# A change to a kernel

A Trainium2 kernel in raw Bass. Each change is traced through the code before it is run; then its result is given, and at the end why.

## The inputs

From the reference program:

~~~python
D_MODEL = 1024
BATCH = 1
SEQ = 128
DEPTH = 2
DEC_BATCH = 1
DEC_SEQ = 128
PAST_LEN = 128
GRID_W = 64
BR_WIDTH = 512
N_BRANCH = 3
RET_HEADS = 4
RET_DK = BR_WIDTH // RET_HEADS
RET_DV = BR_WIDTH // RET_HEADS
RET_CHUNK = 128
NA_HEADS = 4
NA_HD = BR_WIDTH // NA_HEADS
NA_ROWS = 8
NA_COLS = 16
NA_QBLOCK = 16
NA_KBLOCK = 32
CTX_QBLOCK = 128
HG_HEADS = 4
HG_DK = BR_WIDTH // HG_HEADS
HG_DV = BR_WIDTH // HG_HEADS
HG_CHUNK = 32
ROPE_BASE = 10000.0
D_FF = 2816
N_EXPERTS = 8
TOP_K = 2
N_DENSE = (DEPTH + 1) // 2
N_MOE = DEPTH // 2
N_MOD = 6
EPS = 1e-6
F_MIN = 1e-30
NEG_INF = -1e30
D_IN = 12 * BR_WIDTH + N_BRANCH * D_MODEL
SPLITS = [BR_WIDTH * i for i in range(1, 13)]
F32 = jnp.float32
kernel_name = 'hybrid_prefix_diffusion_trunk_step'
_drawn_inputs = setup_inputs
def setup_inputs(seed: int = 0) -> dict:
    key = jax.random.key(seed)
    ks = jax.random.split(key, 24)
    D, W = D_MODEL, BR_WIDTH
    def n(k, shape, s):
        return s * jax.random.normal(k, shape, F32)
    hh = jnp.arange(RET_HEADS, dtype=F32)
    gamma_logit = jnp.log1p(-(2.0 ** (-5.0 - hh))) + (5.0 + hh) * jnp.log(2.0)
    return {
        'x_prompt': n(ks[0], (BATCH, SEQ, D), 1.0),
        'x_sample': n(ks[1], (DEC_BATCH, DEC_SEQ, D), 1.0),
        'c': n(ks[2], (DEC_BATCH, D), 1.0),
        'cache_na_k': n(ks[3], (DEC_BATCH, DEPTH, PAST_LEN, NA_HEADS, NA_HD), 1.0),
        'cache_na_v': n(ks[4], (DEC_BATCH, DEPTH, PAST_LEN, NA_HEADS, NA_HD), 1.0),
        'state_ret': n(ks[5], (DEC_BATCH, DEPTH, 2, RET_HEADS, RET_DK, RET_DV), 1.0),
        'state_hgrn': n(ks[6], (DEC_BATCH, DEPTH, 2, HG_HEADS, HG_DK, HG_DV), 0.5),
        'c_ctx': n(ks[7], (D,), 1.0),
        'w_mod': n(ks[8], (DEPTH, D, N_MOD * D), 0.5 * D ** -0.5),
        'b_mod': n(ks[9], (DEPTH, N_MOD * D), 0.02),
        'norm_g': 1.0 + n(ks[10], (DEPTH, 4, D), 0.02),
        'w_in': n(ks[11], (DEPTH, D, D_IN), D ** -0.5),
        'ret_decay': gamma_logit + n(ks[12], (DEPTH, 2, RET_HEADS), 0.1),
        'na_rpb': n(ks[13], (DEPTH, NA_HEADS, 2 * NA_ROWS - 1, 2 * NA_COLS - 1), 0.1),
        'hg_lb': n(ks[14], (DEPTH, 2, HG_HEADS * HG_DK), 0.1),
        'hg_norm': 1.0 + n(ks[15], (DEPTH, HG_HEADS * HG_DV), 0.02),
        'w_br': n(ks[16], (DEPTH, N_BRANCH, W, D), W ** -0.5),
        'w_o': n(ks[17], (DEPTH, D, D), D ** -0.5),
        'w_ffn_gu': n(ks[18], (N_DENSE, D, 2 * D_FF), D ** -0.5),
        'w_ffn_down': n(ks[19], (N_DENSE, D_FF, D), D_FF ** -0.5),
        'w_router': n(ks[20], (N_MOE, D, N_EXPERTS), D ** -0.5),
        'w_exp_gu': n(ks[21], (N_MOE, N_EXPERTS, D, 2 * D_FF), D ** -0.5),
        'w_exp_down': n(ks[22], (N_MOE, N_EXPERTS, D_FF, D), D_FF ** -0.5),
    }
def setup_inputs(seed=0):
    import zlib
    import numpy as np
    out = dict(_drawn_inputs(seed))
    spreads = {}
    factors = {}
    for name, (base, spread) in spreads.items():
        noise = np.random.default_rng([zlib.crc32(name.encode()), seed]).standard_normal(out[name].shape)
        drawn = base * np.exp(spread * noise) if base else spread * noise
        out[name] = jnp.asarray(drawn.astype(out[name].dtype))
    for name, factor in factors.items():
        out[name] = (out[name] * factor).astype(out[name].dtype)
    return out
~~~

## The kernel

This version passes the check below. Parts that the changes do not touch are left out, as marked.

~~~python
from contextlib import ExitStack
import numpy as np
import concourse.bass as bass
from concourse import mybir
F32 = mybir.dt.float32
R32 = mybir.dt.float32r
I32 = mybir.dt.int32
U32 = mybir.dt.uint32
ALU = mybir.AluOpType
ACT = mybir.ActivationFunctionType
AX_X = mybir.AxisListType.X
P = 128
D = 1024
KD = D // P
# ... lines 15 to 18 left out
E = 8
# ... lines 20 to 27 left out
SLAB = KD * 2 * FS + 2 * D
# ... lines 29 to 31 left out
PIECES = 2 * KD + 3
REST = 3
LAST_PIECES = 3
PAIR = 2 * NFS
CONST_W = {"ident": P, "cos": HD, "sin": HD, "above": P, "below": P, "mask_above": P, "mask_below": P,
           "ramp_up": P, "ramp_down": P, "window": P, "iota": 2 * P, "half": 2, "age": 2, "before": P, "ones": P}
# ... lines 38 to 52 left out
MOD_ORDER = [key for group in MOD_GROUPS for key in group]
# ... lines 54 to 72 left out
    uses, before, at, plan = [0] * SLOTS, [None] * SLOTS, 0, {}
# ... lines 74 to 85 left out
def program(nc, x, c_t, b_mod_t, norm_t, lb_t, decay, hgn, rpb, cache_kt, cache_v, s_ret, s_hg, router, consts, levels,
# ... lines 87 to 89 left out
    with ExitStack() as ctx:
# ... lines 91 to 102 left out
        h_both = sb("h_both", 4 * D, R32).rearrange("p (v g k t) -> p v g k t", v=2, g=2, k=KD)
        h_hi, h_lo = h_both[:, 0], h_both[:, 1]
# ... lines 105 to 108 left out
        h32 = wide.rearrange(gkt, g=2, k=KD)
# ... lines 110 to 113 left out
        w_hi = [w_hi0, w_hi1, w_hi2]
# ... lines 115 to 118 left out
        (gate,), (pick_r, pickT_r, _) = shared([("gate", 2 * D)], [("pick", 2 * 2 * P), ("pickT", 4 * 2 * P), ("gate_rest", W)])
# ... lines 120 to 123 left out
        (u,), (_, act_hi, act_lo, hr_hi, hr_lo, eo_hi, eo_lo) = shared(
# ... lines 125 to 148 left out
        odd_hi, odd_lo = (v.rearrange(gkt, g=2, k=KD) for v in (odd_hi, odd_lo))
        br = br_.rearrange("p (b g c) -> p b g c", b=2, g=2)
        pick = pick_r.rearrange("p (e g m) -> p e g m", e=2, g=2)
# ... lines 152 to 159 left out
        rout_w = sb("rout_w", KD * E).rearrange("p (k e) -> p k e", k=KD)
        cond = sb("cond", KD * 2).rearrange("p (k g) -> p k g", k=KD)
        bm = sb("bm", L * NMOD).rearrange("p (l n) -> p l n", l=L)
        ng = sb("ng", L * 4 * KD).rearrange("p (l n k) -> p l n k", l=L, n=4)
        modc = sb("modc", NMOD * 2).rearrange("p (m k g) -> p m k g", m=6, k=KD)
        cond_pad = sb("cond_pad", KD * (COND_PAD + MOD_STRIP)).rearrange("p (k c) -> p k c", k=KD)
# ... lines 166 to 187 left out
        rl = sb("rl", 2 * E).rearrange("p (g e) -> p g e", g=2)
        rmax = sb("rmax", 2 * 8).rearrange("p (g e) -> p g e", g=2)
        ridx = sb("ridx", 2 * 8, U32).rearrange("p (g e) -> p g e", g=2)
# ... lines 191 to 193 left out
        sel = sb("sel", 2 * E).rearrange("p (g e) -> p g e", g=2)
        place = sb("place", 2 * E).rearrange("p (g e) -> p g e", g=2)
        gslot = sb("gslot", E + 1)
        most_f = sb("most_f", 1)
        most = sb("most", 1, I32)
        r1 = sb("r1", 2 * E).rearrange("p (g e) -> p g e", g=2)
        ps = ctx.enter_context(nc.psum_tensor("ps", [P, 8, 512], F32))
        def con_(name):
            return con[:, CONST_AT[name]:CONST_AT[name] + CONST_W[name]]
        ident = con_("ident")
# ... lines 204 to 221 left out
        dve_step = sem("dve_step")
# ... lines 223 to 335 left out
        place_done = sem("place_done")
# ... lines 337 to 342 left out
        rcopy_ready = sem("router_read")
# ... lines 344 to 379 left out
        def mix_used(l, m):
            key, half, _, count = mix_unit(l, m)
# ... lines 382 to 384 left out
        def part_hi(p, n):
            if p == 2 and n in (NFS - 1, LAST):
                return hr_hi.rearrange("p g c -> p (g c)") if n < NFS else w_hi[0]
            return w_hi[p]
# ... lines 389 to 397 left out
        def piece_count(pair, c):
            return PIECES * pair + c
        ALL_PIECES = piece_count(E // 2 - 1, LAST_PIECES)
        def pieces_of(pair):
            return PIECES if pair < E // 2 - 1 else LAST_PIECES
        def pieces_before(s):
            pair, c = s // PAIR, s % PAIR
            return min(piece_count(pair, min(c - (c > REST), PIECES)), ALL_PIECES)
        def piece_at(s):
            pair, c = s // PAIR, s % PAIR
            c = None if c == REST else c - (c > REST)
            return (pair, c) if c is not None and c < pieces_of(pair) else None
        def tokens(e):
            return (odd_hi, odd_lo) if (e // 2) % 2 else (h_hi, h_lo)
# ... lines 412 to 416 left out
        def _(sp):
            source = {"win": w_in, "br": w_br, "wo": w_o, "ffn": w_ff}
            def load(key):
                s, _, before = plan[key]
# ... lines 421 to 490 left out
        def _(pool):
# ... lines 492 to 494 left out
            def power(out, in_, done, n):
                pool.tensor_tensor(out, in_, con_("half")[:, 0:1].broadcast_to([P, n]), ALU.pow).then_inc(done, 1)
# ... lines 497 to 550 left out
        def _(act):
            A = nc.scalar.activation
            chain = [0]
            def pair(v):
                return v.rearrange("p (b c) -> p b c", b=2)
            def link(ins):
                chain[0] += 1
                ins.then_inc(act_step, 1)
                act.wait_ge(act_step, chain[0])
# ... lines 560 to 567 left out
            link(A(lgw[:, 0, :], lgw[:, 0, :], ACT.Exp, scale=-1.0))
            A(lgw[:, 0, :], lgw[:, 0, :], ACT.Ln, bias=con_("ones")[:, 0:1]).then_inc(gate_exp, 1)
# ... lines 570 to 595 left out
            def read_gates(l, n, g):
                act.wait_ge(gb_done, sum_at(l, n, g))
                bank = gate_bank(l, n, g)
                A(pair(gate_copy(l, n, g)), ps[:, bank:bank + 2, :], ACT.Copy).then_inc(gb_read, 1)
# ... lines 600 to 655 left out
            def input_hi(l, n, groups=(0, 1)):
                for g in groups:
                    for half, read in ((0, ht_act), (1, ht_dve)):
                        act.wait_ge(read, rows_at(l, n, g))
                        blocks = slice(4 * half, 4 * half + 4)
                        A(h_hi[:, g, blocks], h32[:, g, blocks], ACT.Copy).then_inc(h_hi_ready, 1)
            def mix_split(l, m):
# ... lines 663 to 665 left out
                s, u, _ = plan[key]
# ... lines 667 to 712 left out
            def merged_hi(l, g):
                act.wait_ge(mt_done, 2 * l + g + 1)
                A(h_hi[:, g].rearrange("p (b k) t -> p b (k t)", b=2), ps[:, 4 + 2 * g:6 + 2 * g, :], ACT.Copy).then_inc(mt_hi, 1)
# ... lines 716 to 721 left out
            def rows_out_hi(e):
# ... lines 723 to 729 left out
                A(pair(eo_hi[:, e % 2]), ps[:, 4:6, :], ACT.Copy, scale=gslot[:, e:e + 1]).then_inc(eo_hi_ready, 1)
            def read_piece(pair, c):
                act.wait_ge(piece_done, piece_count(pair, c) + 1)
                out = ps[:, TURN, FS:2 * FS]
                if c < 2:
                    ins = A(pickT[:, (2 * pair + c) % 4].rearrange("p g m -> p (g m)"), out, ACT.Copy)
                elif c == 2:
                    for e in range(2):
                        at = e * E + 2 * pair + e
                        ins = A(gslot[:, 2 * pair + e:2 * pair + e + 1], out[:, at:at + 1], ACT.Copy)
                else:
                    k, v = (c - 3) // 2, (c - 3) % 2
                    ins = A(tokens(2 * pair + 2)[v][:, :, k, :], out.rearrange("p (e m) -> p e m", e=2), ACT.Copy)
# ... lines 743 to 775 left out
            def overflow():
                act.wait_ge(place_ready, 1)
                n = act.value_load(most[0:1, 0:1])
                with act.If(n > P):
                    with act.Fori(0, E) as e:
# ... lines 781 to 783 left out
                        A(gslot[:, E:E + 1], ps[:, GU, bass.ds(e, 1)], ACT.Copy).then_inc(piece_read, 1)
# ... lines 785 to 789 left out
                        for i in range(NFS):
# ... lines 791 to 793 left out
                            for p in range(NPART):
                                ins = A(w_hi[p], ring[0][:, p * UNIT:(p + 1) * UNIT], ACT.Copy)
# ... lines 796 to 801 left out
                        A(pair(eo_hi[:, 0]), ps[:, 4:6, :], ACT.Copy, scale=gslot[:, E:E + 1]).then_inc(eo_hi_ready, 1)
                    act.wait_ge(sum_done, E + 1)
            def decay_tables(l):
# ... lines 805 to 807 left out
                for d in range(2):
                    for h in range(H):
                        A(ratt[:, d, h, :], con_(("above", "below")[d]), ACT.Exp, scale=lg[:, l, d, h:h + 1])
                        ins = A(q_dec[:, d, h, :], con_(("ramp_up", "ramp_down")[d]), ACT.Exp,
# ... lines 812 to 918 left out
        def _(pe):
            mm = nc.tensor.matmul
            def modulate(q, group, banks, first):
                i = q - MOD_FROM[group]
                if q < SLOTS:
                    s, u, _ = plan[("mod",) + MOD_ORDER[q]]
                    pe.wait_ge(slab_in[s], 16 * (u + 1))
                    w = ring[s][:, 0:KD * 512]
# ... lines 927 to 929 left out
                w = w.rearrange("p (k c) -> p k c", k=KD)
                width = 512 // len(banks)
                at = COND_PAD - 2 * i
                for half in range(2):
                    for b, bank in enumerate(banks):
                        for strip in range(4):
                            k = 4 * half + strip
                            ins = mm(ps[strip * MOD_STRIP:(strip + 1) * MOD_STRIP, bank, first:first + width],
# ... lines 938 to 942 left out
            def turn_mod(group, bank, first):
# ... lines 944 to 948 left out
                for c in range(4):
                    at = first + c * MOD_STRIP
                    ins = mm(ps[:, bank, at:at + MOD_STRIP], mod_rows[:, c * P:(c + 1) * P], strips, start=True, stop=True)
# ... lines 952 to 960 left out
            def product(out, a_hi, a_lo, b_hi, b_lo, start, stop):
                mm(out, a_hi, b_lo, start=start, stop=False, skip_group_check=True)
                mm(out, a_lo, b_hi, start=False, stop=False, skip_group_check=True)
                return mm(out, a_hi, b_hi, start=False, stop=stop, skip_group_check=True)
# ... lines 965 to 970 left out
            def by_pass(out, a, g, first, hi, lo, hi_made, lo_made, a_made, start, stop):
# ... lines 972 to 974 left out
                for k in range(4):
                    mm(out, a_hi[:, g, first + k, :], hi[:, k, :], start=start and k == 0, stop=False, skip_group_check=True)
                pe.wait_ge(*lo_made)
                for k in range(4):
                    mm(out, a_hi[:, g, first + k, :], lo[:, k, :], start=False, stop=False, skip_group_check=True)
                pe.wait_ge(*a_made[1])
                for k in range(4):
                    ins = mm(out, a_lo[:, g, first + k, :], hi[:, k, :], start=False, stop=stop and k == 3, skip_group_check=True)
# ... lines 983 to 985 left out
            def first_panel(l):
                pe.wait_ge(mod_ready, l + 1)
                for g in range(2):
# ... lines 989 to 991 left out
                    for half in range(2):
                        key, _, hi, count = mix_unit(l, half)
                        lo = ring_lo[plan[key][0]][:, half * UNIT:(half + 1) * UNIT]
                        hi, lo = (v.rearrange("p (k c) -> p k c", k=4) for v in (hi, lo))
                        ins = by_pass(ps[:, g, :], (h_hi, h_lo), g, 4 * half, hi, lo, (mix_hi, count + 1), mix_lo_made(l, half),
# ... lines 997 to 999 left out
            def panel(l, j):
# ... lines 1001 to 1004 left out
                for half in range(2):
# ... lines 1006 to 1008 left out
                    for g in range(2):
                        for k in range(4):
                            ins = product(ps[:, 2 * (j % 2) + g, :], h_hi[:, g, 4 * half + k, :], h_lo[:, g, 4 * half + k, :],
# ... lines 1012 to 1039 left out
            def level(l, v):
# ... lines 1041 to 1046 left out
                for u in range(8):
                    ins = mm(ps[:, 6 + u // 4, (u % 4) * P:(u % 4 + 1) * P], k_lev[:, u * P:(u + 1) * P],
# ... lines 1049 to 1081 left out
            def turn_merged(l, g):
# ... lines 1083 to 1087 left out
                for k in range(KD):
# ... lines 1089 to 1091 left out
            def output(l, g, half):
# ... lines 1093 to 1096 left out
                for part in range(2):
                    hi, lo = unit(l, STEP["wo", half], part, 4)
                    for k in range(4):
                        ins = product(ps[:, 2 * g + half, :], h_hi[:, g, 4 * part + k, :], h_lo[:, g, 4 * part + k, :],
# ... lines 1101 to 1122 left out
            def gate_rows(m, g, bank):
                for k in range(KD):
# ... lines 1125 to 1139 left out
            def gate_up_tile(n, rows, bank, t, p):
# ... lines 1141 to 1146 left out
                a_hi, a_lo = (h_hi, h_lo) if n < NFS else tokens((n - NFS) // NFS)
# ... lines 1148 to 1187 left out
            def ffn():
                steps = len(MOD_GROUPS[FFN_GROUP])
                for i in range(NFS):
# ... lines 1191 to 1195 left out
                    if i == 0:
                        for t in range(2):
                            if t:
                                turn_rows(0, 2, (1,))
                            for p, done in ((0, gua_done), (1, gu_done)):
                                hi, lo = (v.rearrange("p (k c) -> p k c", k=4)
                                          for v in (w_hi[p], ring_lo[slab_slot(0)][:, p * UNIT:(p + 1) * UNIT]))
                                ins = by_pass(ps[:, 4 + t, :], (h_hi, h_lo), t, 4 * p, hi, lo, (hi_ready[p], 1), (lo_ready[p], 1),
# ... lines 1204 to 1232 left out
            def gather(out, b, k):
                for v, rows in enumerate((hr_hi, hr_lo)):
                    for g in range(2):
                        ins = mm(out[:, v * P:(v + 1) * P], rows[:, g, k * P:(k + 1) * P], pick[:, b, g, :], start=(g == 0), stop=(g == 1))
                return ins
            def gather_pair(out, k, v):
                for g in range(2):
                    ins = mm(out, (hr_hi, hr_lo)[v][:, g, k * P:(k + 1) * P], pick[:, :, g, :], start=(g == 0), stop=(g == 1))
                return ins
            def first_gather(k, v, g):
                return mm(ps[:, gather_bank(k), v * 2 * P:(v + 1) * 2 * P], (hr_hi, hr_lo)[v][:, g, k * P:(k + 1) * P],
                          pick[:, :, g, :], start=(v == 0 and g == 0), stop=(v == 1 and g == 1), skip_group_check=True)
            def router_scores(g):
                pe.wait_ge(ht_dve, rows_at(1, 2, g))
                pe.wait_ge(ht_act, rows_at(1, 2, g))
                for k in range(KD):
                    ins = mm(ps[:, 0, g * E:(g + 1) * E], h32[:, g, k, :], rout_w[:, k, :], start=(k == 0), stop=(k == KD - 1))
                ins.then_inc(rlog_done, 1)
            def turn_back(g):
                for half, read in ((0, ht_act), (1, ht_dve)):
                    pe.wait_ge(read, rows_at(1, 2, g))
                    for k in range(4):
                        ins = nc.tensor.transpose(ps[:, 4 + half, k * P:(k + 1) * P], h32[:, g, 4 * half + k, :], ident)
                    ins.then_inc(back_done, 1)
            def places(g):
                pe.wait_ge(sel_ready, g + 1)
# ... lines 1259 to 1268 stand in the diff
                return ins
            def slot_gates(out, b):
                for g in range(2):
                    ins = mm(out, pick.bitcast(F32)[:, b, g, :], rgate[:, g, :], start=(g == 0), stop=(g == 1))
                return ins
            def piece(pair, c, s):
                if s:
                    pe.wait_ge(actT_ready, turn(NFS + s - 1))
                out = ps[:, TURN, FS:2 * FS]
                if c < 2:
                    ins = turn_pick(out, c)
                elif c == 2:
                    pe.wait_ge(place_ready, 1)
                    for e in range(2):
                        ins = slot_gates(out[:, e * E:(e + 1) * E], e)
                else:
                    pe.wait_ge(pick_ready, pair + 3)
                    ins = gather_pair(out, (c - 3) // 2, (c - 3) % 2)
                ins.then_inc(piece_done, 1)
            def scatter(b, at, first, last, groups=(0, 1)):
                for g in groups:
                    for half in range(2):
                        for v, rows in enumerate((eo_hi, eo_lo)):
                            ins = mm(ps[:, 2 * g + half, :], pickT[:, at, g, :], rows[:, b, half * 512:(half + 1) * 512],
# ... lines 1293 to 1298 left out
                return scatter(e % 2, e % 4, e == 0, e == E - 1, groups)
            def add_last():
                pe.wait_ge(piece_read, ALL_PIECES)
                for g, done in ((0, first_sum), (1, sum_done)):
                    for half in range(2):
                        if g == 0:
                            pe.wait_ge(eo_hi_ready, E + half)
                            pe.wait_ge(eo_lo_ready, E + half)
                        for v, rows in enumerate((eo_hi, eo_lo)):
                            ins = mm(ps[:, 2 * g + half, :], pickT[:, (E - 1) % 4, g, :], rows[:, (E - 1) % 2, columns(half)],
                                     start=False, stop=v == 1, skip_group_check=True)
                    ins.then_inc(done, 1)
            def experts():
                pe.wait_ge(pick_ready, 2)
                for v, made in ((0, rows_hi), (1, rows_lo)):
                    pe.wait_ge(made, 3)
                    for k in range(4):
                        ins = first_gather(k, v, 1)
                ins.then_inc(first_gathered, 1)
# ... lines 1318 to 1324 stand in the diff
                ins.then_inc(first_gathered, 1)
                pe.wait_ge(first_read_act, 1)
                pe.wait_ge(first_read_dve, 1)
                for s in range(NFS * E + 1):
                    n, e, i = NFS + s, s // NFS, s % NFS
                    if s:
                        pe.wait_ge(piece_read, pieces_before(s))
                        turn_act(n - 1, 1, TURN)
                    if s == NFS * E:
                        add_expert(E - 2)
                        pe.wait_ge(acth_ready, turn(LAST))
                        pe.wait_ge(actT_ready, turn(LAST))
                        pe.wait_ge(piece_read, ALL_PIECES)
                        gate_rows(5, 0, GU).then_inc(gb_done, 1)
                    if s < NFS * E:
                        gate_up(n, (e % 2,), GU)
                        if s < NFS * E and piece_at(s):
                            piece(*piece_at(s), s)
                    if s:
# ... lines 1344 to 1352 left out
            def overflow():
                pe.wait_ge(place_ready, 1)
                n = pe.value_load(most[0:1, 0:1])
                with pe.If(n > P):
                    pe.wait_ge(gb_read, sum_at(1, 3, 1))
                    with pe.Fori(0, E) as e:
# ... lines 1359 to 1363 left out
                        for k in range(KD):
# ... lines 1365 to 1367 left out
                        for i in range(NFS):
                            parts = [(w_hi[p], ring_lo[0][:, p * UNIT:(p + 1) * UNIT]) for p in range(NPART)]
                            pe.wait_ge(lo_ready[2], base + (i + 1))
                            for p in range(2):
                                hi, lo = (v.rearrange("p (k c) -> p k c", k=4) for v in parts[p])
                                for k in range(4):
                                    ins = product(ps[:, GU, :], h_hi[:, 0, 4 * p + k, :], h_lo[:, 0, 4 * p + k, :], hi[:, k, :],
# ... lines 1375 to 1390 left out
            def pieces(l, j):
                if j in (1, 2, 5, 6, 8, 9, 10):
                    turn_panel(l, (1, 2, 5, 6, 8, 9, 10).index(j))
                if j == 3:
                    pe.wait_ge(t_read_dve, 5 * l + 2)
                    for g in range(2):
                        for h in range(H):
                            ins = mm(ps[:, 6 + g, h * P:(h + 1) * P], rkT[:, g, h, :], rqT[:, g, h, :], start=True, stop=True)
                    ins.then_inc(ratt_done, 1)
                if j == 4:
# ... lines 1401 to 1404 left out
                    for g in range(2):
                        for h in range(H):
                            out = ps[:, 6 + g, h * HD:(h + 1) * HD]
                            ins = mm(out, ratt[:, g, h, :], rv_hi[:, g, h * HD:(h + 1) * HD], start=True, stop=(g == 0))
                            if g:
                                mm(out, qdec[:, 0, h, :], state0[:, 0, h, :], start=False, stop=False)
                                ins = mm(out, qdec[:, 1, h, :], state0[:, 1, h, :], start=False, stop=True)
                    ins.then_inc(ro_done, 1)
                if j == 6:
                    pe.wait_ge(mod_read, l + 1)
                    pe.wait_ge(kdec_ready, l + 1)
                    for d in range(2):
                        for h in range(H):
                            ins = mm(ps[:, 4 + d, h * HD:(h + 1) * HD], kdec[:, d, h * HD:(h + 1) * HD],
                                     rv_hi[:, 0, h * HD:(h + 1) * HD], start=True, stop=True)
                    ins.then_inc(rst_done, 1)
                if j == 7:
# ... lines 1422 to 1424 left out
                    for s, keys in ((0, nkT[:, 1]), (1, ckT)):
                        for h in range(H):
                            ins = mm(ps[:, 4 + s, h * P:(h + 1) * P], nqT[:, 1, h, :], keys[:, h, :], start=True, stop=True)
                    ins.then_inc(na1_done, 1)
                if j == 8:
                    pe.wait_ge(na1_read, l + 1)
                    for h in range(H):
                        ins = mm(ps[:, 4, h * P:(h + 1) * P], nqT[:, 0, h, :], nkT[:, 0, h, :], start=True, stop=True)
# ... lines 1433 to 1446 left out
                if j == 11:
                    pe.wait_ge(pt0_read, l + 1)
                    for h in range(H):
                        hc = slice(h * HD, (h + 1) * HD)
                        mm(ps[:, 4, hc], pT0[:, h, :], nv[:, 0, hc], start=True, stop=True)
                    for h in range(H):
                        hc = slice(h * HD, (h + 1) * HD)
                        mm(ps[:, 5, hc], pT1[:, 0, h, :], nv[:, 1, hc], start=True, stop=False)
                        ins = mm(ps[:, 5, hc], pT1[:, 1, h, :], cv[:, hc], start=False, stop=True)
# ... lines 1456 to 1471 left out
            def recurrence_out(l):
# ... lines 1473 to 1475 left out
                for g in range(2):
                    for h in range(H):
                        hc = slice(h * HD, (h + 1) * HD)
                        u = 4 * g + h
                        ins = mm(ps[:, 6 + g, hc], hatt[:, u * P:(u + 1) * P], rv_hi[:, g, hc], start=True, stop=(g == 0))
                        if g:
                            mm(ps[:, 7, hc], q_lev[:, hc], state0[:, 0, h, :], start=False, stop=False)
                            ins = mm(ps[:, 7, hc], q_lev[:, W + h * HD:W + (h + 1) * HD], state0[:, 1, h, :],
# ... lines 1484 to 1492 left out
                for d in range(2):
                    for h in range(H):
                        hc = slice(h * HD, (h + 1) * HD)
                        ins = mm(ps[:, 4 + d, hc], q_lev[:, d * W + h * HD:d * W + (h + 1) * HD], rv_hi[:, 0, hc],
# ... lines 1497 to 1502 left out
                modulate(q, 0, (0,), 0)
                if q == 2:
                    turn_rows(0, 0)
            turn_mod(0, 2, 0)
            for l in range(L):
                first_panel(l)
                for j in range(NWIN):
                    if j:
                        panel(l, j)
                    pieces(l, j)
                    if (j > 0 or l == 0) and j < len(MOD_GROUPS[MIX_GROUP[l]]):
                        modulate(MOD_FROM[MIX_GROUP[l]] + j, MIX_GROUP[l], (5,), 0)
                    if j in BR_AFTER and j < NWIN - 1:
                        project(l, BR_AFTER[j])
                        level(l, 3 if j == 13 else 6)
                tail(l)
                if l == 0:
                    ffn()
# ... lines 1521 to 1530 stand in the diff
                    pe.wait_ge(rows_lo, 2)
# ... lines 1532 to 1540 stand in the diff
        def _(dve):
            V = nc.vector
            chain = [0]
            def link(ins):
                chain[0] += 1
                ins.then_inc(dve_step, 1)
                dve.wait_ge(dve_step, chain[0])
            def own(ins, s, value):
                ins.then_inc(s, 1)
                dve.wait_ge(s, value)
            V.memset(cond_pad, 0.0).then_inc(pad_ready, 1)
            dve.wait_ge(s_const, 16 * 5)
            dve.wait_ge(s_tables, 16)
            V.tensor_reduce(strips, ident.rearrange("p (s r) -> p r s", s=4), AX_X, ALU.add).then_inc(strips_ready, 1)
            link(V.tensor_tensor(lbw[:, 0, :], lbr[:, 0, :], lbr[:, 1, :], ALU.max))
            V.tensor_tensor(lbw[:, 1, :], lbr[:, 0, :], lbw[:, 0, :], ALU.subtract)
            V.tensor_tensor(lbw[:, 2, :], lbr[:, 1, :], lbw[:, 0, :], ALU.subtract).then_inc(gate_in, 1)
            dve.wait_ge(gate_exp, 1)
            link(V.tensor_tensor(lbw[:, 3, :], lbw[:, 1, :], lbw[:, 2, :], ALU.add))
            link(V.reciprocal(lbw[:, 4, :], lbw[:, 3, :]))
            link(V.tensor_tensor(lbw[:, 1:3, :], lbw[:, 1:3, :], lbw[:, 4, :].unsqueeze(1).broadcast_to([P, 2, 8]), ALU.mult))
            V.tensor_tensor(lb[:, 0, :], lbw[:, 1, :], lbw[:, 1, :], ALU.subtract)
            link(V.tensor_tensor(lbw[:, 5, :], lbw[:, 1, :], lbw[:, 2, :], ALU.add))
            link(V.tensor_tensor(lb[:, 1, :], lbw[:, 5, :], lbw[:, 1, :], ALU.subtract))
            V.tensor_scalar(olb, lb, -1.0, 1.0, ALU.mult, ALU.add)
# ... lines 1566 to 1568 left out
            own(V.scalar_tensor_tensor(lgf, dec, 0.0, lgw[:, 0, :], ALU.min, ALU.subtract), lg_ready, 1)
            for d in range(2):
                ins = V.tensor_scalar(kd[:, :, d, :], lg[:, :, d, :], con_("age")[:, d:d + 1], None, ALU.mult)
# ... lines 1572 to 1574 left out
            def mean_square(l, n, g):
                dve.wait_ge(sq_ready, norm_at(l, n, g))
                V.tensor_scalar(ms[:, g:g + 1], ss[:, 2 * g:2 * g + 1], ss[:, 2 * g + 1:2 * g + 2], EPS, ALU.add, ALU.add)\
# ... lines 1578 to 1581 left out
            def turn_read(l, n, groups=(0, 1)):
                m = 0 if n == 0 else 3
                for g in groups:
                    dve.wait_ge(xt_done, rows_at(l, n, g))
                    for k in range(4, KD):
                        ins = V.tensor_scalar(h32[:, g, k, :], ps[:, 5 + 2 * g, (k - 4) * P:(k - 3) * P],
                                              modc[:, m + 1, k, g:g + 1], modc[:, m, k, g:g + 1], ALU.mult, ALU.add)
# ... lines 1589 to 1594 left out
            def modulation(l, first, end, done, value):
                blocks = slice(first * KD, end * KD)
                at = MOD_ORDER.index((l, 2 * first))
                raw = mod_raw[:, 8 * at:8 * at + 2 * KD * (end - first)]
                link(V.tensor_tensor(modc.rearrange("p m k g -> p (m k) g")[:, blocks], raw.rearrange("p (n g) -> p n g", g=2),
                                     bm[:, l, blocks].unsqueeze(2).broadcast_to([P, (end - first) * KD, 2]), ALU.add))
                for m, n in ((1, 0), (4, 2)):
                    if first <= m < end:
                        ins = V.scalar_tensor_tensor(modc[:, m], modc[:, m], 1.0,
                                                     ng[:, l, n, :].unsqueeze(2).broadcast_to([P, KD, 2]), ALU.add, ALU.mult)
                for m, n in ((2, 1), (5, 3)):
                    if first <= m < end:
                        ins = V.tensor_tensor(modc[:, m], modc[:, m], ng[:, l, n, :].unsqueeze(2).broadcast_to([P, KD, 2]), ALU.mult)
                if done is None:
                    link(ins)
                else:
                    own(ins, done, value)
            def rotate(l, q):
# ... lines 1613 to 1618 left out
                V.tensor_tensor(rope[:, 0, :].rearrange("p (h c) -> p h c", h=H), src.rearrange("p (h c) -> p h c", h=H),
                                con_("cos").unsqueeze(1).broadcast_to([P, H, HD]), ALU.mult)
                sin = con_("sin").rearrange("p (a two f) -> p a two f", a=2, two=2)
# ... lines 1622 to 1625 left out
                link(ins)
                V.tensor_tensor(rope[:, 0, :], rope[:, 0, :], rope[:, 1, :], ALU.add).then_inc(rope_ready, 1)
# ... lines 1628 to 1630 left out
            def pair(v):
# ... lines 1632 to 1640 left out
            def retention_out(l):
# ... lines 1642 to 1644 left out
                link(ins)
                for u in range(8):
                    ins = V.bn_aggr(mv[:, u, :], bnst[:, u, :])
                link(ins)
                V.tensor_scalar(hms, mv[:, :, 1], 1e-5, None, ALU.add).then_inc(ve_ready, 1)
# ... lines 1650 to 1654 left out
                own(ins, ro_read, l + 1)
                dve.wait_ge(win_read, NWIN * l + 4)
                V.tensor_tensor(br[:, 0], br[:, 0], rg_hg, ALU.mult).then_inc(br_ready, 1)
            def logits1(l):
                dve.wait_ge(na1_done, l + 1)
                V.scalar_tensor_tensor(lg1[:, :, 0, :], ps[:, 4, :].rearrange("p (h t) -> p h t", h=H), HD ** -0.5, bias,
                                       ALU.mult, ALU.add)
                own(V.tensor_scalar(lg1[:, :, 1, :], ps[:, 5, :].rearrange("p (h t) -> p h t", h=H), HD ** -0.5, None, ALU.mult),
                    na1_read, l + 1)
                link(V.tensor_reduce(negmax[:, 4:8], lg1.rearrange("p h s t -> p h (s t)"), AX_X, ALU.max))
                V.tensor_scalar(negmax[:, 4:8], negmax[:, 4:8], -1.0, None, ALU.mult).then_inc(max1_ready, 1)
            def logits0(l):
                dve.wait_ge(na0_done, l + 1)
                own(V.tensor_scalar(lg0, ps[:, 4, :].rearrange("p (h t) -> p h t", h=H), HD ** -0.5, None, ALU.mult),
                    na0_read, l + 1)
                link(V.tensor_reduce(negmax[:, 0:4], lg0, AX_X, ALU.max))
                V.tensor_scalar(negmax[:, 0:4], negmax[:, 0:4], -1.0, None, ALU.mult).then_inc(max0_ready, 1)
            def attention_out(l):
                dve.wait_ge(p1_ready, l + 1)
                dve.wait_ge(p0_ready, l + 1)
                link(V.reciprocal(pinv, psums))
# ... lines 1676 to 1680 left out
            def forget(l, d, f, k):
                dve.wait_ge(t_read_act, 2 * l + d + 1)
                for h in range(H):
                    v = f.rearrange("p (g h t) -> p g h t", g=2, h=H)[:, :, h, :]
                    c = 4 * d + h
                    ins = V.tensor_scalar(v, v, olb[:, l, c:c + 1], lb[:, l, c:c + 1], ALU.mult, ALU.add)
                link(ins)
                link(V.tensor_scalar(f, f, F_MIN, None, ALU.max))
                link(V.tensor_scalar(k, f, -1.0, 1.0, ALU.mult, ALU.add))
# ... lines 1690 to 1692 left out
            def products(l, v):
                if v:
                    dve.wait_ge(lev_done, 8 * l + v)
                if v == NLEV:
                    V.tensor_tensor(k_lev, k_f, k_b, ALU.add).then_inc(lev_ready, 1)
# ... lines 1698 to 1708 left out
                link(V.tensor_tensor(xr, xr, sl[:, :, 0:1].broadcast_to(shape), ALU.mult))
                V.tensor_tensor(pr, pr, pl[:, :, s - 1:s].broadcast_to(shape), ALU.mult)
                link(V.tensor_tensor(sl, sl, sr[:, :, 0:1].broadcast_to(shape), ALU.mult))
# ... lines 1712 to 1725 left out
            def input_lo(l, n, groups=(0, 1)):
                for g in groups:
                    for half in range(2):
                        dve.wait_ge(h_hi_ready, input_count(l, n, g, half))
                        blocks = slice(4 * half, 4 * half + 4)
                        V.tensor_tensor(h_lo[:, g, blocks], h32[:, g, blocks], h_hi.bitcast(F32)[:, g, blocks], ALU.subtract)\
# ... lines 1732 to 1743 left out
            def gated(l, n):
# ... lines 1745 to 1747 left out
                for half in range(2):
# ... lines 1749 to 1753 left out
                    own(ins, pr_read, 6 * l + 2 * n + half + 1)
                    if n:
                        link(V.tensor_tensor(merged[:, :, cols], merged[:, :, cols], br[:, 1], ALU.add))
            def last_gated(l, g):
                dve.wait_ge(win_read, NWIN * (l + 1))
                dve.wait_ge(pr_done, 6 * l + g + 5)
                own(V.tensor_tensor(br[:, 1], ps[:, 2 * g:2 * g + 2, :], pair(gates[:, g, :]), ALU.mult),
                    pr_read, 6 * l + g + 5)
                V.tensor_tensor(pair(merged[:, g, :]), pair(merged[:, g, :]), br[:, 1], ALU.add).then_inc(merged_ready, 1)
            def merged_lo(l, g):
                dve.wait_ge(mt_hi, 2 * l + g + 1)
                V.tensor_tensor(h_lo[:, g].rearrange("p (b k) t -> p b (k t)", b=2), ps[:, 4 + 2 * g:6 + 2 * g, :],
                                h_hi.bitcast(F32)[:, g].rearrange("p (b k) t -> p b (k t)", b=2), ALU.subtract).then_inc(mt_read, 1)
# ... lines 1767 to 1776 left out
            def recurrence_out(l):
                for g in range(2):
                    dve.wait_ge(hsq_ready, 2 * l + g + 1)
                    V.tensor_scalar(hms[:, 4 * g:4 * g + 4], hss[:, 4 * g:4 * g + 4], 1.0 / HD, EPS, ALU.mult, ALU.add)\
# ... lines 1781 to 1790 left out
                    if half:
                        dve.wait_ge(gb_read, sum_at(l, n, g))
                        dve.wait_ge(*summed(l, n, g))
                    else:
                        dve.wait_ge(sq_half, sum_at(l, n, g))
                    V.tensor_tensor(xn[:, g, columns(half)], ps[:, 2 * g + half, :], gate_copy(l, n, g)[:, columns(half)], ALU.mult)\
                        .then_inc(done, 1)
            def residual(l, n, g):
                dve.wait_ge(post_read, sum_at(l, n, g))
                dve.wait_ge(rs_ready, norm_at(l, n, g))
                dve.wait_ge(post_half, sum_at(l, n, g))
                for half, done in ((0, x_half), (1, x_new)):
                    V.scalar_tensor_tensor(x_sb[:, g, columns(half)], xn[:, g, columns(half)], rs[:, g:g + 1],
                                           x_sb[:, g, columns(half)], ALU.mult, ALU.add).then_inc(done, 1)
            def split(p, n):
                dve.wait_ge(hi_ready[p], n + 1)
                part, slot = slice(p * UNIT, (p + 1) * UNIT), slab_slot(n)
                V.tensor_tensor(ring_lo[slot][:, part], ring[slot][:, part], part_hi(p, n).bitcast(F32), ALU.subtract)\
                    .then_inc(lo_ready[p], 1)
# ... lines 1810 to 1816 stand in the diff
                dve.wait_ge(mod_done, MOD_FROM[FFN_GROUP] + i + 1)
                rows, sums = mod_rows.rearrange("p (b c) -> p b c", b=2), ps[:, 6:8, FS:2 * FS]
                if i:
                    dve.wait_ge(mod_added, i)
                    ins = V.tensor_tensor(rows, rows, sums, ALU.add)
                else:
                    ins = V.tensor_copy(rows, sums)
                ins.then_inc(mod_added, 1)
            def ffn():
                for i in range(NFS - 1):
                    split(0, i + 1)
                    dve.wait_ge(sil_ready, i + 1)
                    V.tensor_tensor(act_v[:, i % 2], act_s, ps[:, 4:6, FS:2 * FS], ALU.mult).then_inc(act_ready, 1)
                    if i < len(MOD_GROUPS[FFN_GROUP]):
                        add_mod(i)
                    elif i == len(MOD_GROUPS[FFN_GROUP]):
                        link(read_mod(FFN_GROUP, 6, FS))
                        modulation(0, 5, 6, None, 0)
                        modulation(1, 0, 2, mod_ready, 2)
# ... lines 1836 to 1849 left out
            def rows_out_lo(e):
# ... lines 1851 to 1857 left out
                V.scalar_tensor_tensor(pair(eo_lo[:, e % 2]), ps[:, 4:6, :], gslot[:, e:e + 1], pair(eo_hi.bitcast(F32)[:, e % 2]),
# ... lines 1859 to 1874 left out
                        choose(s // PAIR + 1)
                    if n == LAST:
                        split(2, n)
                    dve.wait_ge(sil_ready, turn(n))
                    V.tensor_tensor(act_v[:, s % 2, 0], act_s[:, 0], ps[:, GU, FS:2 * FS], ALU.mult).then_inc(act_ready, 1)
                    if ahead:
                        split(1, n + 1)
                    dve.wait_ge(acth_ready, turn(n))
                    V.tensor_tensor(act_lo[:, 0].rearrange("p j m -> p (j m)"), ps[:, TURN, 0:FS],
                                    act_hi.bitcast(F32)[:, 0].rearrange("p j m -> p (j m)"), ALU.subtract).then_inc(actT_ready, 1)
                    if i == 0 and e:
                        rows_out_lo(e - 1)
                    if n < LAST:
                        split(2, n)
                rows_out_lo(E - 1)
            def overflow():
                n = dve.value_load(most[0:1, 0:1])
                with dve.If(n > P):
# ... lines 1893 to 1899 stand in the diff
                            for p in range(NPART):
                                part = slice(p * UNIT, (p + 1) * UNIT)
                                ins = V.tensor_tensor(ring_lo[0][:, part], ring[0][:, part], w_hi[p].bitcast(F32), ALU.subtract)
                            ins.then_inc(lo_ready[2], 1)
                            dve.wait_ge(sil_ready, base + (i + 2))
                            V.tensor_tensor(act_v[:, 0, 0], act_s[:, 0], ps[:, GU, FS:2 * FS], ALU.mult).then_inc(act_ready, 1)
                            dve.wait_ge(acth_ready, base + (i + 2))
                            V.tensor_tensor(act_lo[:, 0].rearrange("p j m -> p (j m)"), ps[:, TURN, 0:FS],
                                            act_hi.bitcast(F32)[:, 0].rearrange("p j m -> p (j m)"), ALU.subtract).then_inc(actT_ready, 1)
                        dve.wait_ge(eo_hi_ready, e + (E + 2))
                        V.scalar_tensor_tensor(pair(eo_lo[:, 0]), ps[:, 4:6, :], gslot[:, E:E + 1], pair(eo_hi.bitcast(F32)[:, 0]),
                                               ALU.mult, ALU.subtract).then_inc(eo_lo_ready, 1)
# ... lines 1912 to 1920 stand in the diff
                V.tensor_scalar(sel[:, g, :], iota8, rif[:, g, 0:1], None, ALU.is_equal)
                link(V.tensor_scalar(r1[:, g, :], iota8, rif[:, g, 1:2], None, ALU.is_equal))
                own(V.tensor_tensor(sel[:, g, :], sel[:, g, :], r1[:, g, :], ALU.add), sel_ready, g + 1)
# ... lines 1924 to 1930 stand in the diff
                V.tensor_tensor(hr_lo[:, g, columns(half)], ps[:, 4 + half, :], hr_hi.bitcast(F32)[:, g, columns(half)],
                                ALU.subtract).then_inc(rows_lo, 1)
            def routing():
                for half in range(2):
                    token_rows_lo(0, half)
                best_two(1)
                chosen(1)
# ... lines 1938 to 1945 stand in the diff
                dve.wait_ge(rexp_ready, 1)
                link(V.tensor_scalar(rw[:, :, 2:3], rw[:, :, 1:2], 1.0, None, ALU.add))
                link(V.reciprocal(rw[:, :, 3:4], rw[:, :, 2:3]))
                link(V.tensor_tensor(rw[:, :, 4:5], rw[:, :, 1:2], rw[:, :, 3:4], ALU.mult))
                for g in range(2):
                    V.tensor_scalar(rgate[:, g, :], iota8, rif[:, g, 0:1], rw[:, g, 3:4], ALU.is_equal, ALU.mult)
                    ins = V.tensor_scalar(r1[:, g, :], iota8, rif[:, g, 1:2], rw[:, g, 4:5], ALU.is_equal, ALU.mult)
                link(ins)
                own(V.tensor_tensor(rgate, rgate, r1, ALU.add), place_ready, 1)
            def decay_tables(l):
                dve.wait_ge(exps_ready, l + 1)
                for d, name in ((0, "mask_above"), (1, "mask_below")):
                    ins = V.tensor_tensor(ratt[:, d], ratt[:, d], con_(name).unsqueeze(1).broadcast_to([P, H, P]), ALU.mult)
                link(ins)
                V.tensor_tensor(decays, ratt[:, 0], ratt[:, 1], ALU.add)
                dve.wait_ge(s_bias, 16 * (l + 1))
                link(V.tensor_tensor(bias, bias, con_("window").unsqueeze(1).broadcast_to([P, H, P]), ALU.add))
            for l in range(L):
# ... lines 1964 to 1971 left out
                if l == 0:
                    rows(l, 0, 1)
                    link(read_mod(0, 2, 0))
# ... lines 1975 to 1994 left out
                turned(l, 0, pair(u1[:, 0:D]))
                rotate(l, 1)
                ahead(l, "win", 2)
                turned(l, 1, pair(u1[:, D:2 * D]))
# ... lines 1999 to 2004 left out
                turned(l, 2, pair(u2[:, 0:D]))
                own(read_mod(MIX_GROUP[l], 4, 0), mod_read, l + 1)
# ... lines 2007 to 2010 left out
                turned(l, 3, pair(u2[:, D:2 * D]))
# ... lines 2012 to 2014 left out
                turned(l, 4, pair(hq))
# ... lines 2016 to 2103 left out
def _layout(a):
# ... lines 2105 to 2115 left out
    out["c_t"] = np.stack([g("c_ctx"), g("c")[0]]).reshape(2, KD, P).transpose(2, 1, 0).reshape(P, KD, 2)
    out["b_mod_t"] = g("b_mod").reshape(L, NMOD, P).transpose(2, 0, 1)
    out["norm_t"] = g("norm_g").reshape(L, 4, KD, P).transpose(3, 0, 1, 2)
# ... lines 2119 to 2129 left out
    out["router"] = g("w_router")[0].reshape(KD, P, E).transpose(1, 0, 2)
# ... lines 2131 to 2134 left out
    out["w_mod"] = panels(g("w_mod"), 512, KD).reshape(L * NSLAB_MOD, P, KD * 512)
    out["w_in"] = panels(g("w_in"), 512, KD)
    out["w_br"] = panels(g("w_br"), D, 4)[:, :, 0]
    out["w_o"] = panels(g("w_o"), 512, KD)
    gu = np.concatenate([g("w_ffn_gu"), g("w_exp_gu")[0]])
    gu = gu.reshape(E + 1, KD, P, 2, NFS, FS).transpose(0, 4, 2, 1, 3, 5).reshape(E + 1, NFS, P, KD * 2 * FS)
# ... lines 2141 to 2144 left out
def _constants(rows):
# ... lines 2146 to 2155 left out
    parts = {
# ... lines 2157 to 2160 left out
        "window": np.where(inside, 0.0, -1e30), "iota": np.broadcast_to(np.arange(2 * P), (P, 2 * P)),
        "half": np.full((P, 2), -0.5), "age": np.concatenate([P - 1 - m, m], axis=1), "before": m < n, "ones": np.ones((P, P)),
# ... lines 2163 to 2189 left out
~~~

## The check

Each version is built for the chip and then run in the instruction-level simulator with its race detector on. The run must end, and the outputs must be finite and agree with the reference within bounds. A version can fail by a data race, a semaphore race, a deadlock, NaN or inf, wrong values, a read of memory that it has not written, or a refusal by the build. The simulator fills memory that was never written with NaN and refuses most reads of bytes that still belong to an earlier tile.

## Change 1, to the kernel above

~~~diff
--- before.py
+++ after.py
@@ -1259,10 +1259,11 @@
                 out = ps[:, 0, (2 + g) * E:(3 + g) * E]
                 ins = mm(out, con_("before"), sel[:, g, :], start=True, stop=(g == 0))
                 if g:
-                    mm(out, con_("ones"), sel[:, 0, :], start=False, stop=True)
-                    for h in range(2):
-                        ins = mm(ps[:, 0, 4 * E:5 * E], con_("ones"), sel[:, h, :], start=(h == 0), stop=(h == 1))
+                    ins = mm(out, con_("ones"), sel[:, 0, :], start=False, stop=True)
                 ins.then_inc(place_done, 1)
+            def stay_warm(n):
+                for _ in range(n):
+                    mm(ps[:, 1, :], h_hi[:, 1, 0, :], w_hi[0][:, 0:512], start=True, stop=True)
             def turn_pick(out, b):
                 for g in range(2):
                     ins = nc.tensor.transpose(out[:, g * P:(g + 1) * P], pick.bitcast(F32)[:, b, g, :], ident)
@@ -1318,7 +1319,12 @@
                 for v, made in ((0, rows_hi), (1, rows_lo)):
                     pe.wait_ge(made, 4)
                     first_gather(4, v, 1)
-                for k in range(5, KD):
+                for g in range(2):
+                    ins = mm(ps[:, 0, 4 * E:5 * E], con_("ones"), sel[:, g, :], start=(g == 0), stop=(g == 1))
+                ins.then_inc(place_done, 1)
+                for k in (6, 7, 5):
+                    if k == 5:
+                        pe.wait_ge(rcopy_ready, 1)
                     for v in range(2):
                         for g in range(2):
                             ins = first_gather(k, v, g)
@@ -1521,10 +1527,12 @@
                 else:
                     turn_back(0)
                     router_scores(0)
+                    stay_warm(10)
                     places(0)
                     turn_rows(l, 2, (1,))
                     pe.wait_ge(pick_ready, 1)
                     pe.wait_ge(rows_hi, 2)
+                    stay_warm(5)
                     for k in range(3):
                         first_gather(k, 0, 0)
                     router_scores(1)
@@ -1532,9 +1540,11 @@
                     turn_back(1)
                     for k in (3, 4):
                         first_gather(k, 0, 0)
-                    for k in range(5):
+                    for k in range(2):
                         first_gather(k, 1, 0)
                     places(1)
+                    for k in range(2, 5):
+                        first_gather(k, 1, 0)
                     experts()
                     overflow()
         @block.vector
@@ -1810,7 +1820,7 @@
             def choose(pair, groups=(0, 1)):
                 for e in range(2):
                     for g in groups:
-                        ins = V.tensor_scalar(pick[:, e, g, :], con_("iota")[:, 0:P], place[:, g, 2 * pair + e:2 * pair + e + 1], None,
+                        ins = V.tensor_scalar(pick[:, e, g, :], con_("iota")[:, 1:P + 1], place[:, g, 2 * pair + e:2 * pair + e + 1], None,
                                               ALU.is_equal)
                 ins.then_inc(pick_ready, 1)
             def add_mod(i):
@@ -1893,7 +1903,8 @@
                     with dve.Fori(0, E) as e:
                         base = e * NFS + NFS * (E + 1)
                         for g in range(2):
-                            ins = V.tensor_scalar(pick[:, 0, g, :], con_("iota")[:, P:2 * P], place[:, g, bass.ds(e, 1)], None, ALU.is_equal)
+                            ins = V.tensor_scalar(pick[:, 0, g, :], con_("iota")[:, P:2 * P], 1.0, place[:, g, bass.ds(e, 1)],
+                                                  ALU.add, ALU.is_equal)
                         ins.then_inc(pick_ready, 1)
                         for i in range(NFS):
                             dve.wait_ge(hi_ready[2], base + (i + 1))
@@ -1912,9 +1923,9 @@
                     dve.wait_ge(sum_done, E + 1)
             def best_two(g):
                 dve.wait_ge(rlog_done, g + 1)
-                own(V.tensor_copy(rl[:, g, :], ps[:, 0, g * E:(g + 1) * E]), rcopy_ready, g + 1)
-                link(V.max(rmax[:, g, :], rl[:, g, :]))
-                link(V.max_index(ridx[:, g, :], rmax[:, g, :], rl[:, g, :]))
+                scores = ps[:, 0, g * E:(g + 1) * E]
+                link(V.max(rmax[:, g, :], scores))
+                link(V.max_index(ridx[:, g, :], rmax[:, g, :], scores))
                 link(V.tensor_copy(rif[:, g, :], ridx[:, g, :]))
             def chosen(g):
                 iota8 = con_("iota")[:, 0:E]
@@ -1924,7 +1935,6 @@
             def placed(g):
                 dve.wait_ge(place_done, g + 1)
                 link(V.scalar_tensor_tensor(place[:, g, :], ps[:, 0, (2 + g) * E:(3 + g) * E], 1.0, sel[:, g, :], ALU.add, ALU.mult))
-                link(V.tensor_scalar(place[:, g, :], place[:, g, :], -1.0, None, ALU.add))
                 choose(0, (g,))
             def token_rows_lo(g, half):
                 dve.wait_ge(rows_hi, 2 * g + half + 1)
@@ -1938,8 +1948,9 @@
                 V.tensor_tensor(rw[:, :, 1:2], rmax[:, :, 1:2], rmax[:, :, 0:1], ALU.subtract).then_inc(rdiff_ready, 1)
                 token_rows_lo(1, 0)
                 placed(1)
-                link(V.tensor_reduce(most_f, ps[:, 0, 4 * E:5 * E], AX_X, ALU.max))
                 token_rows_lo(1, 1)
+                dve.wait_ge(place_done, 3)
+                own(V.tensor_reduce(most_f, ps[:, 0, 4 * E:5 * E], AX_X, ALU.max), rcopy_ready, 1)
             def route_gates():
                 iota8 = con_("iota")[:, 0:E]
                 V.tensor_copy(most, most_f)
~~~

### Trace

1. Hunks in the diff's order.
 - `places(g)`: the two `con_("ones")` matmuls into `ps[:, 0, 4*E:5*E]` leave it. `stay_warm(n)` appears, writing bank 1 from `h_hi[:, 1, 0, :]` and `w_hi[0][:, 0:512]`.
 - `experts()` on the tensor queue: the total goes into bank 0 columns 32:40 with a third `place_done`. Gathers run 6, 7, 5, and `rcopy_ready` >= 1 is awaited before 5.
 - Main line: `stay_warm(10)` and `stay_warm(5)` are added, and `places(1)` moves ahead of the low-part gathers for k = 2, 3, 4.
 - `choose`: iota columns 1:129 instead of 0:128.
 - Vector `overflow`: iota plus 1.0 compared with `place`.
 - `best_two`: the copy to `rl` goes, so `max` and `max_index` read PSUM and two `rcopy_ready` increments disappear.
 - `placed`: the subtraction of 1 goes.
 - `routing`: the reduce moves last, behind `place_done` >= 3, and increments `rcopy_ready`.

2. Slot arithmetic. Before, `place` was (count+1)*sel-1: -1 for an unselected token, count for a selected one, compared with 0..127. Now it is 0 or count+1, compared with iota columns 1:129, which hold 1..128. Token with count 0: 1 == 1 in column 0. Count 127: 128 in column 127. Unselected: 0 matches nothing. `"iota"` has 2*P = 256 columns, so 1:129 is inside. In overflow, iota 128..255 plus 1 gives 129..256, and count 128 becomes 129, matching column 0. An immediate followed by a `[P,1]` scalar is a legal pair. Values are unchanged; any other reader of `place` would stand in unseen lines.

3. `best_two` operands. `V.max` has one PSUM input; `max_index` takes `rmax` from SBUF and `scores` from PSUM. The Trainium skill's PSUM page permits VectorE reads of PSUM and at most one tensor input from it. Eight fp32 elements are read, the same values as the copy held. Both are followed by `link`, which closes the same-engine read-after-write on `rmax` and `ridx`.

4. Does the tensor engine write bank 0 while `max` or `max_index` is reading it? For g=0, the scores finish at `rlog_done` 1. Next on the tensor queue come the warm matmuls in bank 1, then `places(0)`, which waits on `sel_ready` 1. That is incremented in `chosen(0)`, after both linked reads. For g=1, after `rlog_done` 2, the queue touches banks 4 and 5 (`turn_back(1)`) and gather banks until `places(1)`, which waits on `sel_ready` 2. `gather_bank` is unseen. The earlier code's copy needed bank 0 quiet only for a shorter time, but gathers 0 to 4 in bank 0 would clash with the scores and places written and read there, so they cannot use it. `router_scores(1)` writes bank 0 after `pick_ready` 1, hence after `placed(0)` read columns 16:24. Ordered.

5. Removed increments of `rcopy_ready`. They were made through `own`, whose own wait was the printed consumer. Printed tensor code had no wait on it. Now there is one increment, one `own` wait for 1 and one tensor wait for 1. A wait in an unseen ScalarE line cannot be judged.

6. Counts of `place_done`: `places(0)` gives 1, `places(1)` gives 2, `experts()` gives 3. `placed(g)` waits for g+1 and the reduce for 3. All come from one in-order queue, so no value is met by another's increment.

7. Cycle hunt. Vector `routing`: `token_rows_lo(0, 0..1)`, `best_two(1)`, `chosen(1)`, `token_rows_lo(1,0)`, `placed(1)`, `token_rows_lo(1,1)`, wait for 3. Tensor: `router_scores(1)`, wait for `rows_lo` 2, `turn_back(1)`, gathers, `places(1)`, gathers, then `experts` with `pick_ready` 2, rows 3, rows 4, total (3), gathers 6 and 7, wait for `rcopy_ready`, gather 5. `rows_lo` 4 comes from `token_rows_lo(1,1)`, now before the vector wait for 3, not after it. Had the reduce stayed before it, the tensor wait for 4 would have closed a cycle. It closes without one.

8. The total in bank 0. `sel[:, 0/1]` is final at `sel_ready` 2, awaited in `places(1)`. Its `start=True` clears bits over the whole bank, but the scores and places there are complete groups and keep their data. `placed(1)`'s read of columns 24:32 ends before `pick_ready` 2, awaited at the head of `experts()`. The reduce then reads 32:40, and the next possible overwrite, gather 5, waits for `rcopy_ready`. Gathers 6 and 7 run beside the reduce. Are they outside bank 0? `gather_bank` is left out; the guard sits only on k = 5, which fits bank 0 belonging to 5, but no printed line decides it. With eight gathers of 512 columns each, eight banks are needed, so exactly one k can own bank 0.

9. Order of gathers with flags. For each k, v=0,g=0 with start precedes v=1,g=0 and the g=1 parts. For k = 0, 1 the low parts precede `places(1)`, for 2 to 4 they follow; each bank is its own group, so nothing is cleared. The last `ins` is k=5, v=1, g=1, so `first_gathered` covers 6 and 7 as matmuls complete in order.

10. `stay_warm` destination. Bank 1 held the output rows for g=0, half 1. Their printed reader, `xn[:, g, columns(half)]` from `ps[:, 2*g + half, :]`, precedes `residual`, the norm and the turned `h32`, whose `ht_dve` and `ht_act` are awaited by `router_scores(0)`. Group 1 rows lie in banks 2 and 3. A later gather in bank 1 begins with start, which clears the whole bank's bits, so warm sums do not leak, including into columns 256:512. Nothing reads the warm result.

11. `stay_warm` operands. Both are float32r, 128 and 512 wide. `h_hi[:, 1, 0, :]` was last written by `merged_hi(1, 1)`, which `output(1, 1, half)` read on this queue. Its next writer would be the reading of the first gather, behind `first_gathered`, later on the same queue. Does anything write `w_hi[0]` meanwhile? ScalarE must make the high part of slab NFS there through `part_hi(0, NFS)`. The wait before that write and its place in ScalarE's order are left out. If it comes after the first gather is read, it is ordered, and so it is if it comes before the `ht_act` increment that `router_scores(0)` awaits; if between, warm matmuls read it with no wait on `hi_ready[0]`. The vector side shows no `split` inside `routing` or `route_gates`, which fits a late split but does not decide it.

12. `token_rows_lo(1, 1)` before the reduce: it reads bank 5 and waits for `rows_hi` 4, independent of bank 0. `most` is copied from `most_f` later, after `own`. Fine.

13. Weighing. Arithmetic, semaphore counts, bank 0 order but for the unseen `gather_bank`, and the absence of a cycle all close on printed lines. The riskiest new access is the warm matmuls' read of `w_hi[0]`, where a data race is possible but shown by no line. `h_hi` closes by `first_gathered`, bank 0 by `pe.wait_ge(rcopy_ready, 1)`. The forecast is a pass, with a data race on `w_hi[0]` as the main alternative.

Verdict before the run: it passes the check (chance of passing: 66 in 100).

### Result

The version passed the check. It also gave the right result on a Trainium2 chip.

## Why change 1 passed

A near version failed with a data race:

~~~text
PsumBankConflict: PSUM bank conflict (core 0): DVE READ(ps) and the earlier PE WRITE(ps) both use PSUM bank 0, partitions 0-31, and nothing orders them: the earlier instruction is PE instruction #4010 and engine DVE is only synchronized with PE instructions through #4005.
Prior Instruction I-8140 :  PE Matmult out=[dt.float32@ps_set+32:[[4096, 128], [1, 8]]] in=[dt.float32@sel_set+8:[[16, 128], [1, 8]], dt.float32@con_set+1668:[[1796, 128], [1, 128]]] start_tensor_calc=False stop_tensor_calc=True tile_size=(128, 128) tile_position=(0, 0)  update:S[place_done]++1
[cut]
~~~

From that version to this one:

~~~diff
--- before.py
+++ after.py
@@ -1320,4 +1320,7 @@
                     pe.wait_ge(made, 4)
                     first_gather(4, v, 1)
+                for g in range(2):
+                    ins = mm(ps[:, 0, 4 * E:5 * E], con_("ones"), sel[:, g, :], start=(g == 0), stop=(g == 1))
+                ins.then_inc(place_done, 1)
                 for k in (6, 7, 5):
                     if k == 5:
@@ -1543,7 +1546,4 @@
                     for k in range(2, 5):
                         first_gather(k, 1, 0)
-                    for g in range(2):
-                        ins = mm(ps[:, 0, 4 * E:5 * E], con_("ones"), sel[:, g, :], start=(g == 0), stop=(g == 1))
-                    ins.then_inc(place_done, 1)
                     experts()
                     overflow()
~~~

The weakest place is PSUM bank 0, where `placed(1)` reads columns 24:32 and the tensor queue writes the total into columns 32:40. The columns are disjoint, but the message treats one bank and partition group as the unit, and so does the Trainium skill's PSUM page: different addresses in one bank and quadrant still collide.

In the near version the total followed `places(1)` and the three gathers `for k in range(2, 5)`, with no wait between. Before its read `placed(1)` waits only for `place_done` 2. The message fits: DVE is synchronized through #4005, likely the last matmul of `places(1)`; three gathers and two total matmuls later is #4010. Its operands, `ps_set+32` and `sel_set+8`, are the second total matmul. The message does not name the DVE instruction; likely it is the `scalar_tensor_tensor` of `placed(1)`.

In this version the same matmuls stand inside `experts()`, behind `pe.wait_ge(pick_ready, 2)`. The second `pick_ready` increment comes from `choose(0, (g,))`, after that read has been linked. In the kernel before the change, the total was issued inside `places(1)` before the `place_done` increment, so the vector side's wait for `place_done` 2 covered it. Afterwards `dve.wait_ge(place_done, 3)` orders the reduce behind the total, and `pe.wait_ge(rcopy_ready, 1)` holds gather 5 until the reduce is done.

The trace in hindsight. Step 8 decided it: `placed(1)`'s read ends before `pick_ready` 2, awaited at the head of `experts()`. The near version's run confirms that this wait is the needed order. Step 7 also holds, since `token_rows_lo(1, 1)` precedes the wait for `place_done` 3. With `gather_bank` left out, step 4 inferred that gathers 0 to 4 avoid bank 0 and step 8 that one k, fitting k = 5, owns it; step 11 left open when ScalarE writes `w_hi[0]`. The simulator pass settles that no race on these was reported there; the chip run gave the right result.

To carry over. When a matmul is moved past the semaphore increment that used to cover it, check every other engine's access to that whole PSUM bank, not only its columns, and find the wait that now stands between them.
